# Closing of the softmax row sum in the global attention: the final add, the split into two parts and the row-sum matmuls spread over ticks, the add and the low-part subtraction moved to GpSimd

A Trainium2 kernel in Tile, reviewed for correctness before it was run.

## The reference

~~~python
import jax, jax.numpy as jnp
from jax import lax
import numpy as np
D_MODEL = 1024
BATCH = 1
SEQ = 128
DEPTH = 1
DEC_BATCH = 1
DEC_SEQ = 1024
PAST_LEN = 128
GRID_W = 64
HEAD_DIM = 64
N_HEADS_A = 8
N_KV_A = 2
N_HEADS_B = 8
N_KV_B = 2
WIDTH_A = N_HEADS_A * HEAD_DIM
WIDTH_B = N_HEADS_B * HEAD_DIM
MIX_WIDTH = WIDTH_A + WIDTH_B
KV_W_A = N_KV_A * HEAD_DIM
KV_W_B = N_KV_B * HEAD_DIM
SPLIT_SIZES = (WIDTH_A, KV_W_A, KV_W_A, WIDTH_A, WIDTH_B, KV_W_B, KV_W_B, WIDTH_B)
SPLIT_IDX = tuple(int(v) for v in np.cumsum(SPLIT_SIZES)[:-1])
IN_WIDTH = int(sum(SPLIT_SIZES))
Q_BLOCK = 128
WINDOW = 128
ROPE_THETA = 10000.0
EPS = 1e-6
NEG_INF = -1e30
kernel_name = "hybrid_parallel_gqa_window_diffusion_step"
def rmsnorm(x, gain):
    xf = x.astype(jnp.float32)
    y = xf * lax.rsqrt(jnp.mean(xf * xf, axis=-1, keepdims=True) + EPS)
    return (y * gain.astype(jnp.float32)).astype(x.dtype)
def modulation(cond, w_mod, b_mod):
    m = (jax.nn.silu(cond) @ w_mod + b_mod)[..., None, :]
    shift, scale, gate = jnp.split(m, 3, axis=-1)
    return shift, scale, gate
def axial_rope(n_tokens):
    rows = n_tokens // GRID_W
    row = jnp.repeat(jnp.arange(rows, dtype=jnp.float32), GRID_W)
    col = jnp.tile(jnp.arange(GRID_W, dtype=jnp.float32), rows)
    n_freq = HEAD_DIM // 4
    inv = ROPE_THETA ** (-jnp.arange(n_freq, dtype=jnp.float32) / n_freq)
    ar = row[:, None] * inv[None, :]
    ac = col[:, None] * inv[None, :]
    ang = jnp.concatenate([ar, ar, ac, ac], axis=-1)
    return jnp.cos(ang)[:, None, :], jnp.sin(ang)[:, None, :]
def apply_rope(x, cos, sin):
    xf = x.astype(jnp.float32)
    r1, r2, c1, c2 = jnp.split(xf, 4, axis=-1)
    rot = jnp.concatenate([-r2, r1, -c2, c1], axis=-1)
    return (xf * cos + rot * sin).astype(x.dtype)
def project(h, w_in, qn_a, kn_a, qn_b, kn_b):
    b, t, _ = h.shape
    p = h @ w_in
    q_a, k_a, v_a, g_a, q_b, k_b, v_b, g_b = jnp.split(p, SPLIT_IDX, axis=-1)
    q_a = rmsnorm(q_a.reshape(b, t, N_HEADS_A, HEAD_DIM), qn_a)
    k_a = rmsnorm(k_a.reshape(b, t, N_KV_A, HEAD_DIM), kn_a)
    v_a = v_a.reshape(b, t, N_KV_A, HEAD_DIM)
    q_b = rmsnorm(q_b.reshape(b, t, N_HEADS_B, HEAD_DIM), qn_b)
    k_b = rmsnorm(k_b.reshape(b, t, N_KV_B, HEAD_DIM), kn_b)
    v_b = v_b.reshape(b, t, N_KV_B, HEAD_DIM)
    return q_a, k_a, v_a, g_a, q_b, k_b, v_b, g_b
def sink_column(sink, kv, shape_prefix):
    s = sink.astype(jnp.float32).reshape(kv, -1)[:, :, None, None]
    return jnp.broadcast_to(s, shape_prefix + (1,))
def gqa_dense(q, k, v, sink=None):
    b, t, h, d = q.shape
    kv = k.shape[2]
    qg = q.reshape(b, t, kv, h // kv, d)
    s = jnp.einsum('btkgd,bskd->bkgts', qg, k).astype(jnp.float32) * (d ** -0.5)
    if sink is not None:
        s = jnp.concatenate([sink_column(sink, kv, s.shape[:-1]), s], axis=-1)
        p = jax.nn.softmax(s, axis=-1)[..., 1:]
    else:
        p = jax.nn.softmax(s, axis=-1)
    o = jnp.einsum('bkgts,bskd->btkgd', p.astype(v.dtype), v)
    return o.reshape(b, t, h * d)
def global_attn_latent(q, k_lat, v_lat, k_ctx, v_ctx):
    b, n, h, d = q.shape
    kv = k_lat.shape[2]
    g = h // kv
    k_all = jnp.concatenate([k_ctx, k_lat], axis=1)
    v_all = jnp.concatenate([v_ctx, v_lat], axis=1)
    nb = n // Q_BLOCK
    qb = q.reshape(b, nb, Q_BLOCK, kv, g, d).transpose(1, 0, 2, 3, 4, 5)
    def one_block(qblk):
        s = jnp.einsum('bqkgd,bskd->bkgqs', qblk, k_all).astype(jnp.float32) * (d ** -0.5)
        p = jax.nn.softmax(s, axis=-1).astype(v_all.dtype)
        return jnp.einsum('bkgqs,bskd->bqkgd', p, v_all)
    o = lax.map(one_block, qb)
    return o.transpose(1, 0, 2, 3, 4, 5).reshape(b, n, h * d)
def window_attn_latent(q, k_lat, v_lat, k_ctx, v_ctx, sink):
    b, n, h, d = q.shape
    kv = k_lat.shape[2]
    g = h // kv
    nb = n // Q_BLOCK
    pad = ((0, 0), (Q_BLOCK, Q_BLOCK), (0, 0), (0, 0))
    kp = jnp.pad(k_lat, pad).reshape(b, nb + 2, Q_BLOCK, kv, d)
    vp = jnp.pad(v_lat, pad).reshape(b, nb + 2, Q_BLOCK, kv, d)
    kband = jnp.concatenate([kp[:, :-2], kp[:, 1:-1], kp[:, 2:]], axis=2)
    vband = jnp.concatenate([vp[:, :-2], vp[:, 1:-1], vp[:, 2:]], axis=2)
    qb = q.reshape(b, nb, Q_BLOCK, kv, g, d)
    scale = d ** -0.5
    s_band = jnp.einsum('bnqkgd,bnskd->bnkgqs', qb, kband).astype(jnp.float32) * scale
    qpos = jnp.arange(Q_BLOCK)[:, None]
    kpos = jnp.arange(3 * Q_BLOCK)[None, :] - Q_BLOCK
    rel = kpos - qpos
    abs_j = (jnp.arange(nb) * Q_BLOCK)[:, None, None] + kpos[None]
    valid = (jnp.abs(rel)[None] <= WINDOW) & (abs_j >= 0) & (abs_j < n)
    s_band = jnp.where(valid[None, :, None, None], s_band, NEG_INF)
    s_ctx = jnp.einsum('bnqkgd,bskd->bnkgqs', qb, k_ctx).astype(jnp.float32) * scale
    n_ctx = k_ctx.shape[1]
    s = jnp.concatenate([sink_column(sink, kv, s_ctx.shape[:-1]), s_ctx, s_band], axis=-1)
    p = jax.nn.softmax(s, axis=-1).astype(v_lat.dtype)
    p_ctx = p[..., 1:1 + n_ctx]
    p_band = p[..., 1 + n_ctx:]
    o = (jnp.einsum('bnkgqs,bskd->bnqkgd', p_ctx, v_ctx)
         + jnp.einsum('bnkgqs,bnskd->bnqkgd', p_band, vband))
    return o.reshape(b, n, h * d)
def merge_out(o_a, g_a, o_b, g_b, w_out):
    return jnp.concatenate([o_a * jax.nn.silu(g_a), o_b * jax.nn.silu(g_b)], axis=-1) @ w_out
def setup_inputs(seed: int = 0) -> dict:
    key = jax.random.key(seed)
    ks = jax.random.split(key, 20)
    f32 = jnp.float32
    nrm = lambda k, shape, s: jax.random.normal(k, shape, f32) * s
    return {
        "x_prompt": nrm(ks[0], (BATCH, SEQ, D_MODEL), 1.0),
        "x_sample": nrm(ks[1], (DEC_BATCH, DEC_SEQ, D_MODEL), 1.0),
        "cache_k_a": nrm(ks[2], (DEC_BATCH, DEPTH, PAST_LEN, N_KV_A, HEAD_DIM), 1.0),
        "cache_v_a": nrm(ks[3], (DEC_BATCH, DEPTH, PAST_LEN, N_KV_A, HEAD_DIM), 1.0),
        "cache_k_b": nrm(ks[4], (DEC_BATCH, DEPTH, PAST_LEN, N_KV_B, HEAD_DIM), 1.0),
        "cache_v_b": nrm(ks[5], (DEC_BATCH, DEPTH, PAST_LEN, N_KV_B, HEAD_DIM), 1.0),
        "c": nrm(ks[6], (DEC_BATCH, D_MODEL), 1.0),
        "c_ctx": nrm(ks[7], (D_MODEL,), 1.0),
        "w_mod": nrm(ks[8], (DEPTH, D_MODEL, 3 * D_MODEL), 0.02),
        "b_mod": nrm(ks[9], (DEPTH, 3 * D_MODEL), 0.02),
        "norm_gain": 1.0 + nrm(ks[10], (DEPTH, D_MODEL), 0.02),
        "w_in": nrm(ks[11], (DEPTH, D_MODEL, IN_WIDTH), D_MODEL ** -0.5),
        "qn_a": 1.0 + nrm(ks[12], (DEPTH, HEAD_DIM), 0.02),
        "kn_a": 1.0 + nrm(ks[13], (DEPTH, HEAD_DIM), 0.02),
        "qn_b": 1.0 + nrm(ks[14], (DEPTH, HEAD_DIM), 0.02),
        "kn_b": 1.0 + nrm(ks[15], (DEPTH, HEAD_DIM), 0.02),
        "sink_b": nrm(ks[16], (DEPTH, N_HEADS_B), 0.5),
        "w_out": nrm(ks[17], (DEPTH, MIX_WIDTH, D_MODEL), MIX_WIDTH ** -0.5),
    }
def reference(x_prompt, x_sample, cache_k_a, cache_v_a, cache_k_b, cache_v_b, c, c_ctx,
              w_mod, b_mod, norm_gain, w_in, qn_a, kn_a, qn_b, kn_b, sink_b, w_out):
    n_lat = x_sample.shape[1]
    cos, sin = axial_rope(n_lat)
    xp = x_prompt
    xs = x_sample
    new_k_a, new_v_a, new_k_b, new_v_b = [], [], [], []
    for l in range(DEPTH):
        shift, scale, gate = modulation(c_ctx, w_mod[l], b_mod[l])
        h = rmsnorm(xp, norm_gain[l]) * (1.0 + scale) + shift
        q_a, k_a, v_a, g_a, q_b, k_b, v_b, g_b = project(h, w_in[l], qn_a[l], kn_a[l], qn_b[l], kn_b[l])
        o_a = gqa_dense(q_a, k_a, v_a)
        o_b = gqa_dense(q_b, k_b, v_b, sink_b[l])
        xp = xp + gate * merge_out(o_a, g_a, o_b, g_b, w_out[l])
        new_k_a.append(k_a)
        new_v_a.append(v_a)
        new_k_b.append(k_b)
        new_v_b.append(v_b)
        shift, scale, gate = modulation(c, w_mod[l], b_mod[l])
        h = rmsnorm(xs, norm_gain[l]) * (1.0 + scale) + shift
        q_a, k_a, v_a, g_a, q_b, k_b, v_b, g_b = project(h, w_in[l], qn_a[l], kn_a[l], qn_b[l], kn_b[l])
        q_a = apply_rope(q_a, cos, sin)
        k_a = apply_rope(k_a, cos, sin)
        q_b = apply_rope(q_b, cos, sin)
        k_b = apply_rope(k_b, cos, sin)
        o_a = global_attn_latent(q_a, k_a, v_a, cache_k_a[:, l], cache_v_a[:, l])
        o_b = window_attn_latent(q_b, k_b, v_b, cache_k_b[:, l], cache_v_b[:, l], sink_b[l])
        xs = xs + gate * merge_out(o_a, g_a, o_b, g_b, w_out[l])
    nk_a = jnp.stack(new_k_a, axis=1)
    nv_a = jnp.stack(new_v_a, axis=1)
    nk_b = jnp.stack(new_k_b, axis=1)
    nv_b = jnp.stack(new_v_b, axis=1)
    return (xp, xs, nk_a, nv_a, nk_b, nv_b)
_drawn_inputs = setup_inputs
def setup_inputs(seed=0):
    import zlib
    import numpy as np
    out = dict(_drawn_inputs(seed))
    spreads = {}
    factors = {'cache_k_a': 8.0,
     'cache_v_a': 8.0,
     'cache_k_b': 7.668,
     'cache_v_b': 6.31,
     'norm_gain': 3.059,
     'qn_a': 8.0,
     'kn_a': 2.791,
     'qn_b': 8.0,
     'kn_b': 3.039,
     'sink_b': 8.0}
    for name, (base, spread) in spreads.items():
        noise = np.random.default_rng([zlib.crc32(name.encode()), seed]).standard_normal(out[name].shape)
        drawn = base * np.exp(spread * noise) if base else spread * noise
        out[name] = __import__('jax').numpy.asarray(drawn.astype(out[name].dtype))
    for name, factor in factors.items():
        out[name] = (out[name] * factor).astype(out[name].dtype)
    return out
~~~

## The kernel before

This version passed the check below.

Parts that the change does not touch are left out, as marked.

~~~python
from contextlib import ExitStack
import numpy as np
import concourse.bass as bass
import concourse.tile as tile
from concourse import mybir
from concourse._compat import with_exitstack
F32 = mybir.dt.float32
F32R = mybir.dt.float32r
BF16 = mybir.dt.bfloat16
AF = mybir.ActivationFunctionType
ALU = mybir.AluOpType
AX = mybir.AxisListType
PSUM = bass.MemoryType.PSUM
DRAM = bass.MemoryType.DRAM
P = 128
D = 1024
KT = D // P
HD = 64
NT = 9
TOK = NT * P
NL = 8
GRID_W = 64
THETA = 10000.0
EPS = 1e-6
NEG = -1e30
CQ = {0: 0, 1: 1280}
CG = {0: 768, 1: 2048}
CKV = {0: 512, 1: 1792}
WRAW = 3
PROMPT_AT = 32
KS = (0, 1, 4, 5, 2, 3, 6, 7)
PL_DVE = (1, 2, 3)
SUMS_AT = 3
LAG = 3
LEAD = 4
EARLY = (0, 2)
LOADED = 4
NAT_AT = (0, 1, 2, 3)
NAT_FIRST = (0, 1, 2, 3)
MX_AT = (-4, -3, -2, -2, -1, 4, 5, 5, 7, 7, 8, 8)
MX_FIRST = (0, 1, 2, 2, 3, 4, 4, 5, 6, 6, 7, 8)
PH_DVE = 0
MX_END = 10
SPLIT_LAG = 2
WO_LATE = {12: 8, 13: 9, 11: 21, 14: 22, 15: 23}
WO_STEPS = ((0, 4, 4), (1, 5, 5), (2, 6), (3, 7), (4, 8, 6), (5, 9), (6, 11), (7, 12, 10), (8, 13), (9, 14), (10, 16))
TURN = 2
PUT_LOW = 2
QUERY_AT = (0, 2, 3, 6)
PAD = 2
SECOND_FROM = 5
WARM = (8, 4)
LOADLEAD = 5
OUTRATE = 2.5
PADRATE = 3
ADDED = (4, 9)
POOL_LO = ("gb",)
NOG = 5
PES = 3
GATE_LATE = 2
END_AT = (1, 4, 6, 9)
PROMPT_END = (2, 4, 5, 7)
QTS = 5
PROMPT_LEAD = 4
EX_AT = (2, 2, 5)
ROWS_AT = (1, 1, 4, 6)
KV_ORDER = [0] + list(range(1, NT))
GATE_AT = (3, 7)
QUERY_LAST = (0, 1, 2, 4)
CACHE_AT = 8
VC_AT = 6
ONES_AT = 14
KEY_AT = (1, 3, 4)
KEY_TURN = 3
KEYS = 3
AHEAD = 3
THIRDS = [(0, 512), (512, 768), (768, TOK)]
GROUP = (1, 2, 4)
def place(t):
    return (t - 1) % NT
def in_order(tc, engines=None):
    last = {}
    for ins in tc.nc.cur_bb.bb.instructions:
# ... lines 84 to 86 left out
        if e in last:
            tc.add_manual_dep(ins, last[e].name,
# ... lines 89 to 92 left out
def hybrid_step(ctx, tc, x_prompt, x_sample, cache_k_a, cache_v_a, cache_k_b, cache_v_b,
# ... lines 94 to 100 left out
    dram = ctx.enter_context(tc.tile_pool(name="dram", bufs=1, space=DRAM))
    q_dram = [[dram.tile([P, 1024], F32, name=f"qd{t}_{m}") for m in range(2)] for t in range(NT)]
    g_dram = dram.tile([16 * HD, TOK], F32, name="gd")
    gate_row = dram.tile([2, D], F32, name="gate_row")
    r_dram = [dram.tile([4, P], F32, name=f"rd{i}") for i in range(2 * NL)]
    agenda = {}
    now = [0]
    def later(n, f):
        agenda.setdefault(now[0] + n, []).append(f)
    def tick():
        now[0] += 1
        for f in agenda.pop(now[0], ()):
            f()
    ps = ctx.enter_context(tc.tile_pool(name="ps", bufs=1, space=PSUM))
    BANKS = {"A": 2, "B": 2, "C": 2, "D": 1, "E": 1}
    turn = {"mm": 0, "tr": 0}
    mm_tags = ["BAAB"]
    def bank(tag, name):
        return ps.tile([P, 512], F32, tag=tag, name=name, bufs=BANKS[tag])
# ... lines 120 to 125 left out
    cst = ctx.enter_context(tc.tile_pool(name="cst", bufs=1))
    ident_r = cst.tile([P, P], F32R, name="ident_r")
    ident_b = cst.tile([P, P], BF16, name="ident_b")
    few = ctx.enter_context(tc.tile_pool(name="few", bufs=1, side="right"))
    sink = few.tile([P, 8], F32, name="sink")
    nsink = few.tile([P, 8], F32, name="nsink")
    mhalf = few.tile([P, 8], F32, name="mhalf")
    nc.vector.memset(mhalf, -0.5)
    m_nat = [few.tile([P, 4], F32R, name=f"m_nat{i}") for i in range(2)]
    diag = few.tile([4, 4], F32, name="diag")
    few.tile([P, 8], F32, name="pad0")
    def rsqrt_mean(pool, ss, n, width, name):
        ms = pool.tile([P, width], F32, tag="ms", name=f"ms_{name}")
        nc.vector.tensor_scalar(ms, ss, 1.0 / n, EPS, op0=ALU.mult, op1=ALU.add)
        r = pool.tile([P, width], F32, tag="rs", name=f"rs_{name}")
        nc.gpsimd.tensor_tensor(r, ms, mhalf[:, :width], op=ALU.pow)
        return r
    p1 = ExitStack()
    hp = ctx.enter_context(tc.tile_pool(name="hT", bufs=1))
    h_tile = {}
    for i, (a, b) in enumerate(THIRDS):
        for lo in range(2):
            for c in range(0, KT, GROUP[i]):
                h_tile[lo, i, c] = hp.tile([P, GROUP[i], b - a], F32R, tag=f"h{lo}{i}{c}", name=f"h{lo}_{i}_{c}")
    def h_at(lo, i, k, to):
        c = k - k % GROUP[i]
        return h_tile[lo, i, c][:, k - c, to]
    def third(ts):
        for i, (a, b) in enumerate(THIRDS):
            if a <= ts.start and ts.stop <= b:
                return i, slice(ts.start - a, ts.stop - a)
    sm = p1.enter_context(tc.tile_pool(name="sm", bufs=1))
    gain4 = sm.tile([P, 4, HD], F32, name="gain4")
    gsw4 = sm.tile([P, 4, HD], F32, name="gsw4")
    a_mod = sm.tile([P, KT, 2], F32, name="a_mod")
    b_col = sm.tile([P, KT, 2], F32, name="b_col")
    silc = sm.tile([P, 16], F32, name="silc")
    sm.tile([P, 16], F32, name="pad1")
    wrp = p1.enter_context(tc.tile_pool(name="wr", bufs=WRAW))
    wp = p1.enter_context(tc.tile_pool(name="w", bufs=8))
    class Weights:
        def __init__(self, cols, tag):
            self.pools = [(wrp, WRAW)] * KT
            self.cols, self.tag, self.hi, self.lo, self.raw = cols, tag, [], [], []
        def load(self):
            k = len(self.raw)
# ... lines 172 to 174 left out
            raw = pool.tile([P, 512], F32, tag="raw", name=f"raw{self.tag}_{k}", bufs=bufs)
            o = 0
            for c0, n in self.cols:
                nc.sync.dma_start(raw[:, o : o + n], w_in[P * k : P * k + P, c0 : c0 + n])
                o += n
            self.raw.append(raw)
        def load_all(self):
            for _ in range(sum(n for _, n in set(self.pools))):
                self.load()
        def split(self, eng=None):
            k = len(self.hi)
            h = wp.tile([P, 512], F32R, tag="whi", name=f"whi{self.tag}_{k}")
            l = wp.tile([P, 512], F32R, tag="wlo", name=f"wlo{self.tag}_{k}")
            nc.scalar.copy(h, self.raw[k])
            eng = eng or (nc.gpsimd if self.tag in POOL_LO and k % 2 else nc.vector)
            eng.tensor_tensor(l, self.raw[k], h, op=ALU.subtract)
            self.hi.append(h)
            self.lo.append(l)
            self.load()
    W_QA = Weights([(CQ[0], 512)], "qa")
    W_QB = Weights([(CQ[1], 512)], "qb")
    W_GA = Weights([(CG[0], 512)], "ga")
    W_KV = Weights([(CKV[0], 256), (CKV[1], 256)], "kv")
    W_GB = Weights([(CG[1], 512)], "gb")
    def project(out, w, t, k):
        i, tok = third(slice(P * place(t), P * place(t) + P))
        nc.tensor.matmul(out, h_at(0, i, k, tok), w.hi[k], start=(k == 0), stop=False)
        nc.tensor.matmul(out, h_at(0, i, k, tok), w.lo[k], start=False, stop=False)
        nc.tensor.matmul(out, h_at(1, i, k, tok), w.hi[k], start=False, stop=(k == KT - 1))
    def gate_products(out, w, ch, ts, k, first=True, last=True, part=None):
        cs = slice(P * ch, P * ch + P)
        if part != 1:
            gate_high(out, w, cs, ts, k, first)
        if part != 0:
            i, to = third(ts)
            nc.tensor.matmul(out, w.hi[k][:, cs], h_at(1, i, k, to), start=False, stop=(k == KT - 1 and last))
    def gate_high(out, w, cs, ts, k, first):
        i, to = third(ts)
        nc.tensor.matmul(out, w.hi[k][:, cs], h_at(0, i, k, to), start=(k == 0 and first), stop=False)
        nc.tensor.matmul(out, w.lo[k][:, cs], h_at(0, i, k, to), start=False, stop=False)
    beside = [0.0, 0.0, []]
    def block(out, mm, nxt, end):
# ... lines 217 to 248 left out
    FIRST = [1, 2, 3, 4, 5, 6]
    with tc.tile_pool(name="st", bufs=2, side="right") as st:
        ident = st.tile([P, P], F32, name="ident", bufs=1)
        nc.sync.dma_start(ident, k_ident)
        nc.vector.tensor_copy(ident_r, ident)
        nc.vector.tensor_copy(ident_b, ident)
        nc.gpsimd.tensor_copy(diag, ident[0:4, 0:4])
        colt = st.tile([P, 48], F32, name="colt", bufs=1)
        nc.sync.dma_start(colt, cols)
        st.tile([P, 16], F32, name="pad3", bufs=1)
        wm = []
        def load_wm(j):
            w = st.tile([P, KT, 2, P], F32, tag="wm", name=f"wm{j}", bufs=3)
            for ks in (slice(0, 4), slice(4, 8)) if j == 0 else (slice(0, 8),):
                nc.sync.dma_start(w[:, ks], w_mod_ss[j][:, ks])
            wm.append(w)
        nc.scalar.activation(silc, colt[:, 0:16], AF.Silu)
        bsc1 = st.tile([P, 8], F32, name="bsc1", bufs=1)
        st.tile([P, 24], F32, name="pad4", bufs=1)
        nc.vector.tensor_scalar(bsc1, colt[:, 32:40], 1.0, None, op0=ALU.add)
        sil2 = silc.rearrange("p (c k) -> p k c", c=2)
        sil32 = st.tile([P, KT, 32], F32, name="sil32", bufs=1)
        nc.gpsimd.memset(sil32, 0.0)
        nc.vector.tensor_copy(sil32[:, :, 0:2], sil2)
        mrows, pmod = {}, {}
        def modulate_rows(j):
# ... lines 275 to 279 left out
            mrows[j] = st.tile([P, 256], F32, tag="mrows", name=f"mrows{j}")
            (nc.scalar.copy if j > 1 else nc.vector.tensor_copy)(mrows[j], pm[:, 0:256])
        def modulate(j):
            pm = pmod.pop(j)[:, 256:512]
# ... lines 284 to 286 left out
            m4 = st.tile([P, 2, 2], F32, tag="m4", name=f"m4_{j}")
            nc.vector.tensor_reduce(m4, pm.rearrange("p (s g c) -> p s c g", s=2, c=32)[:, :, 0:2, :], axis=AX.X,
                                    op=ALU.add)
            nc.vector.tensor_scalar(a_mod[:, j, :], m4[:, 0], bsc1[:, j : j + 1], colt[:, 16 + j : 17 + j],
                                    op0=ALU.add, op1=ALU.mult)
            nc.vector.tensor_scalar(b_col[:, j, :], m4[:, 1], colt[:, 24 + j : 25 + j], None, op0=ALU.add)
        xn, rx, px = {}, {}, {}
        xT = st.tile([P, KT, TOK], F32, name="xT", bufs=1)
        def load_x(t):
            xn[t] = st.tile([P, D], F32, tag="xn", name=f"xn{t}", bufs=4)
            nc.sync.dma_start(xn[t], x_tile[t])
        def squares(t):
            sq = st.tile([P, D], BF16, tag="sq", name=f"sq{t}", bufs=1)
            ss = st.tile([P, 1], F32, tag="ss", name=f"ss{t}")
            nc.scalar.activation(sq, xn[t], AF.Square, accum_out=ss)
            ms = st.tile([P, 1], F32, tag="ms", name=f"msx{t}")
            nc.gpsimd.tensor_scalar(ms, ss, 1.0 / D, EPS, op0=ALU.mult, op1=ALU.add)
            rx[t] = st.tile([P, 1], F32, tag="rs", name=f"rsx{t}", bufs=4)
            nc.gpsimd.tensor_tensor(rx[t], ms, mhalf[:, 0:1], op=ALU.pow)
        def scaled(t):
            nc.vector.tensor_scalar(xn[t], xn[t], rx.pop(t), None, op0=ALU.mult)
        def turned_tile(t, tags, between=None):
            for c in range(2):
# ... lines 310 to 312 left out
                for i in range(4):
                    k = 4 * c + i
                    nc.tensor.transpose(px[t, c][:, P * i : P * i + P], xn[t][:, P * k : P * k + P], ident)
        def keep(t, c, copy):
            at = slice(P * place(t), P * place(t) + P)
            copy(xT[:, 4 * c : 4 * c + 4, at], px.pop((t, c)).rearrange("p (k n) -> p k n", n=P))
        def modulated(j, t0, n, cond):
            w = P * n
# ... lines 321 to 323 left out
            hf = st.tile([P, 512], F32, tag="hf", name=f"hf{j}_{t0}", bufs=3)
            nc.scalar.activation(h_at(0, i, j, to), xT[:, j, dst], AF.Identity, scale=a, bias=b)
            nc.vector.tensor_scalar(hf[:, :w], xT[:, j, dst], a, b, op0=ALU.mult, op1=ALU.add)
            nc.gpsimd.tensor_tensor(h_at(1, i, j, to), hf[:, :w], h_at(0, i, j, to), op=ALU.subtract)
        for t in (1, 2, 3, 4):
            load_x(t)
# ... lines 330 to 349 left out
        def more():
            if second:
                modulated(*second.pop(0))
        copies = nc.scalar.copy, nc.vector.tensor_copy
        for t in (1, 2, 3, 4):
            squares(t)
# ... lines 356 to 364 left out
        keep(3, 0, copies[0])
        W_GA.split(nc.gpsimd)
        turned_tile(4, "AB", lambda: modulate(0))
        keep(4, 0, copies[0])
# ... lines 369 to 376 left out
        sg_tile.append(lambda n: st.tile([P, 512], F32, tag="sg", name=n))
        rest = {3: 7, 4: 8, 5: 0}
        for j in range(1, KT + 2):
# ... lines 380 to 433 left out
            if KT - 2 <= j < KT:
                raw = st.tile([P, KT, 2, P], F32, tag="wm", name=f"raw_qa{j}", bufs=3).rearrange(
# ... lines 436 to 460 left out
    def rope_products(pool, qn, nh, tab_c, tab_s, t, name, bufs=2):
        cb = tab_c[:, t - 1, :].unsqueeze(1).to_broadcast([P, nh, HD])
        ra = pool.tile([P, nh, HD], F32, tag="ra", name=f"ra_{name}", bufs=bufs)
        nc.vector.tensor_tensor(ra, qn, cb, op=ALU.mult)
        rb = pool.tile([P, nh, HD], F32, tag="rb", name=f"rb_{name}", bufs=bufs)
# ... lines 466 to 472 left out
    def rope_tables(pool, which, wait):
        out = []
        for n, src, g in (("tcos", k_cos, gain4), ("tsin", k_sin, gsw4)):
            tab = pool.tile([P, NL, HD], F32, name=f"{n}{which}", bufs=1)
            nc.sync.dma_start(tab, src)
            later(wait, lambda tab=tab, g=g: nc.vector.tensor_tensor(
                tab, tab, g[:, which, :].unsqueeze(1).to_broadcast([P, NL, HD]), op=ALU.mult))
            out.append(tab)
        return out
    with tc.tile_pool(name="qt", bufs=2, side="right") as qt:
        for w in (W_QB, W_KV):
            w.pools = [(qt, KT)] * KT
        sil32 = qt.tile([P, KT, 32], F32, name="sil32g", bufs=1)
# ... lines 486 to 499 left out
        def load_wg(i):
            n, b = divmod(i, 2)
            wg.append(qt.tile([P, 4, 512], F32, tag="wg", name=f"wg{i}"))
            nc.sync.dma_start(wg[i], w_mod_g[512 * b : 512 * b + 512, 512 * n : 512 * n + 512].rearrange(
                "(k p) n -> p k n", p=P))
        def query(pq, m, t, tabs, n=1):
# ... lines 506 to 508 left out
            def squares():
                sq = qt.tile([P, 8, HD], F32, tag="sq", name=f"sq{nm}")
                nc.scalar.activation(sq, pqv, AF.Square)
                ss = qt.tile([P, 8], F32, tag="ss", name=f"ss{nm}")
                nc.vector.tensor_reduce(ss, sq, axis=AX.X, op=ALU.add)
                v["r"] = rsqrt_mean(qt, ss, HD, 8, nm)
            def scale():
                qn = qt.tile([P, 8, HD], F32, tag="qn", name=f"qn{nm}")
# ... lines 517 to 520 left out
            def rotated():
                qf = qt.tile([P, 4, 2, HD], F32, tag="qf", name=f"qf{nm}", bufs=3)
                out = qf.rearrange("p h g d -> p g h d")
                pair = lambda a: a.rearrange("p (g h) d -> p g h d", g=2)
                if t:
                    nc.vector.tensor_tensor(out, *(pair(a) for a in v["rot"]), op=ALU.add)
                else:
                    nc.vector.tensor_tensor(
# ... lines 529 to 531 left out
            def turned():
# ... lines 533 to 536 left out
                qo = [qt.tile([P, 512], F32R, tag=f"qo{i}", name=f"qo{i}{nm}") for i in range(2)]
                nc.scalar.copy(qo[0], ptq)
                put(qo[0], 0)
                later(1, lambda: low(ptq, qo))
            def low(ptq, qo):
                nc.vector.tensor_tensor(qo[1], ptq, qo[0], op=ALU.subtract)
                later(PUT_LOW, lambda: put(qo[1], 1))
            def put(part, i):
                for g in range(2):
                    nc.scalar.dma_start(q_dram[t][m][64 * i : 64 * i + 64, 512 * g : 512 * g + 512],
                                       part[64 * g : 64 * g + 64].bitcast(F32))
            for d, f in zip(QUERY_LAST if (m, t) == (1, 0) else QUERY_AT, (squares, scale, rotated, turned)):
                later(n + d, f)
        tabs = {0: rope_tables(qt, 0, 2)}
        for m in range(2):
            w, nxt = ((W_QA, W_QB), (W_QB, W_KV))[m]
            ts = list(range(1, NT)) + [0]
            for t in ts:
# ... lines 555 to 557 left out
                if (m, t) in ((0, ts[-2]), (1, ts[GATE_AT[0]])):
# ... lines 559 to 561 left out
                    if n == 0:
                        bgt = qt.tile([34, 512], F32, name="bg", bufs=1)
                    bg.append(bgt[32 * n : 32 * n + 2])
                    nc.sync.dma_start(bg[n], b_mod[:, 2 * D + 512 * n : 2 * D + 512 * n + 512].to_broadcast([2, 512]))
                if t == ts[-2]:
# ... lines 567 to 572 left out
        vc = wrp.tile([P, 512], F32, tag="raw", name="vc")[:, 0:256].rearrange("p (m g d) -> p m g d", m=2, g=2)
# ... lines 574 to 577 left out
        for t in KV_ORDER[:AHEAD]:
            pk = bank_mm(f"pk{t}")
            block(pk, lambda k: project(pk, W_KV, t, k), None, False)
            pks.append(pk)
        while agenda:
            tick()
    kv = ctx.enter_context(tc.tile_pool(name="kv", bufs=1, side="right"))
    kha = kv.tile([P, 2, 9, P], F32R, name="kha")
    kla = kv.tile([68, 2, 9, P], F32R, name="kla")
    khb = kv.tile([P, 2, 12, P], F32R, name="khb")
    klb = kv.tile([P, 2, 12, P], F32R, name="klb")
    khp = kv.tile([P, 4, P], F32R, name="khp")
    klp = kv.tile([P, 4, P], F32R, name="klp")
    v_hi = kv.tile([P, 2, 20, 2, HD], F32R, name="v_hi")
    ones_v = kv.tile([P, HD], F32R, name="ones_v")
    POS = [0, 2, 3, 5, 6, 8, 9, 11]
    def window(t):
        return (0 if t == 1 else POS[t - 2]), (12 if t == NL else POS[t] + 1)
    def split_values(src, j):
        nc.vector.tensor_tensor(v_hi[:, :, j : j + 2, 1, :], src, v_hi[:, :, j : j + 2, 0, :], op=ALU.subtract)
    with tc.tile_pool(name="kt", bufs=2) as kt:
        W_GB.pools[WRAW : WRAW + 2] = [(kt, 2)] * 2
        sg_tile.append(lambda n: kt.tile([P, 512], F32, tag="kh", name=n, bufs=KEYS))
        later(4, lambda: nc.gpsimd.tensor_scalar(ones_v, gain4[:, 0, :], 0.0, 1.0, op0=ALU.mult, op1=ALU.add))
        ones = ident_r.bitcast(F32)[64:68].unsqueeze(1)
        for out, n in ((kla[64:68].rearrange("p g b n -> p (g b) n"), 18), (klp[64:68, 0:2], 2)):
            later(ONES_AT, lambda out=out, n=n: nc.vector.tensor_scalar(
                out, ones.to_broadcast([4, n, P]), 0.0, 1.0, op0=ALU.mult, op1=ALU.add))
        tabs = []
        for n, src in (("kcos", k_cos), ("ksin", k_sin)):
            tabs.append(kt.tile([P, NL, HD], F32, name=n, bufs=1))
# ... lines 609 to 611 left out
        def put_keys(k2, blk, idx, nm, n):
            def turned():
# ... lines 614 to 618 left out
                if blk < 0:
                    nc.scalar.copy(khp, p4)
                    low = [(klp[0:64, 0:2], p4[0:64, 0:2], khp[0:64, 0:2]), (klp[:, 2:4], p4[:, 2:4], khp[:, 2:4])]
                else:
                    nc.scalar.copy(kha[:, :, blk, :], p4[:, 0:2])
                    low = [(kla[0:64, :, blk, :], p4[0:64, 0:2], kha[0:64, :, blk, :])]
                    if blk == 0:
                        for g in range(2):
                            four = p4[:, 2 + g].unsqueeze(1).to_broadcast([P, 4, P])
                            nc.scalar.copy(khb[:, g, 1::3, :], four)
                            low.append((klb[:, g, 1::3, :], four, khb[:, g, 1::3, :]))
                    else:
                        at = POS[blk - 1]
                        nc.scalar.copy(khb[:, :, at, :], p4[:, 2:4])
                        low.append((klb[:, :, at, :], p4[:, 2:4], khb[:, :, at, :]))
                later(1, lambda: [nc.vector.tensor_tensor(*a, op=ALU.subtract) for a in low])
            later(n + KEY_TURN, turned)
        def put_values(src, t):
            j = 2 * t if t else 18
            nc.scalar.copy(v_hi[:, :, j : j + 2, 0, :], src)
            later(1, lambda: split_values(src, j))
        def key(pk, t, idx):
# ... lines 641 to 643 left out
            def squares():
                sq = kt.tile([P, 2, 2, HD], F32, tag="sq", name=f"sq{nm}", bufs=1)
                nc.scalar.activation(sq, pkv[:, :, 0], AF.Square)
                ss = kt.tile([P, 4], F32, tag="ss", name=f"ss{nm}")
                nc.vector.tensor_reduce(ss, sq.rearrange("p m g d -> p (m g) d"), axis=AX.X, op=ALU.add)
                v["r"] = rsqrt_mean(kt, ss, HD, 4, nm)
                put_values(pkv[:, :, 1], t)
                if t == 0:
                    vn = kt.tile([P, 4, HD], F32, name="vn", bufs=1).rearrange("p (m g) d -> p m g d", m=2)
                    nc.scalar.copy(vn, pkv[:, :, 1])
                    for m in range(2):
                        nc.sync.dma_start((new_v_a, new_v_b)[m][0, 0], vn[:, m])
            def scale():
                kn = kt.tile([P, 4, HD], F32, tag="kn", name=f"kn{nm}", bufs=1)
# ... lines 658 to 665 left out
            def final():
                k2 = kt.tile([P, 4, 2, HD], F32, tag="kh", name=f"k2{nm}", bufs=KEYS)
                if t:
                    nc.vector.tensor_tensor(k2, *(two(a) for a in v["rot"]), op=ALU.add)
                else:
                    nc.vector.tensor_copy(k2, two(v["kn"]))
# ... lines 672 to 674 left out
                tick_now()
            for d, f in zip(KEY_AT, (squares, scale, final)):
                later(d, f)
        def tick_now():
            for f in agenda.pop(now[0], ()):
                f()
        def cached():
            k2 = kt.tile([P, 4, 2, HD], F32, tag="kh", name="k2c", bufs=KEYS)
            nc.scalar.copy(k2, two(kc))
            put_keys(k2, 0, 0, "c", 0)
            tick_now()
        later(CACHE_AT, cached)
        later(VC_AT, lambda: nc.scalar.copy(v_hi[:, :, 0:2, 0, :], vc))
        later(VC_AT + 1, lambda: split_values(vc, 0))
        for n, t in enumerate(KV_ORDER):
# ... lines 690 to 699 left out
        later(1, lambda: sg_tile.append(lambda n: wrp.tile([P, 512], F32, tag="raw", name=n)))
# ... lines 701 to 703 left out
    qs = ctx.enter_context(tc.tile_pool(name="qs", bufs=2, side="right"))
    qs.tile([P, 8], F32, name="pad2", bufs=1)
    qp = ctx.enter_context(tc.tile_pool(name="qp", bufs=2, side="right"))
    units = [(t, m, g) for t in range(1, NT) for g in range(2) for m in range(2)]
    units[PROMPT_AT:PROMPT_AT] = [(0, m, g) for g in range(2) for m in range(2)]
    NU = len(units)
# ... lines 710 to 712 left out
    def u_load(i):
        t, m, g = units[i]
        more = i % QTS > 3
        qt_ = (qp2[0] if more else qp).tile([P, 512], F32R, tag="qt", name=f"qt{i}", bufs=QTS - 4 if more else 4)
        nc.sync.dma_start(qt_.bitcast(F32), q_dram[t][m][:, 512 * g : 512 * g + 512])
        qtile[i] = qt_
    def max_items(i):
        t, m, g = units[i]
        out = []
        def item(h, b):
            if h == 0 and b == 0:
                mxtile[i] = qs.tile([P, 4, 3], F32, tag="mx", name=f"mx{i}", bufs=3)
# ... lines 725 to 735 left out
        def finish():
            qb_ = qp.tile([68, 512], F32R, tag="qb", name=f"qb{i}", bufs=2)
# ... lines 738 to 741 left out
            if t > 0:
                m4 = qs.tile([P, 4], F32, tag="m4", name=f"m4{i}", bufs=3)
# ... lines 744 to 754 left out
        for h in range(4 if t else 1):
            for b in range(3 if t > 0 else 1):
                out.append(lambda h=h, b=b: item(h, b))
        return out, finish
    def weight_items(i):
        t, m, g = units[i]
        v = {}
        def small(name):
            return qs.tile([P, 4], F32, tag=name, name=f"{name}{i}")
        def first(n):
            if t:
                penat[i] = qp2[0].tile([P, 4, 512], F32, tag="pen", name=f"pen{i}")[:, :, 0:n]
            else:
                penat[i] = w3.tile([P, 512], F32, tag="pe", name=f"pen{i}", bufs=PES).rearrange(
# ... lines 769 to 774 left out
        def item(h):
# ... lines 776 to 784 left out
            nc.vector.tensor_tensor_reduce(s, s, mask[:, m0 : m0 + n], -1.0, nsink[:, 4 * g + h : 4 * g + h + 1],
                                           op0=ALU.add, op1=ALU.min, accum_out=v["nm"][:, h : h + 1])
            later(1, lambda: exp(h, s, -1.0))
        def prompt():
# ... lines 789 to 799 left out
        def finish():
            nc.gpsimd.tensor_tensor(v["ex"], v["nm"], sink[:, 4 * g : 4 * g + 4], op=ALU.add)
            if t:
                later(EX_AT[0], sinks)
# ... lines 804 to 811 left out
        def total():
            nc.gpsimd.tensor_tensor(v["sum"], v["sum"], v["ex"], op=ALU.add)
        def divide():
            nc.vector.reciprocal(v["inv"], v["sum"])
# ... lines 816 to 821 left out
            later(ROWS_AT[2], rows)
            later(ROWS_AT[3], lambda: nc.gpsimd.tensor_tensor(sgl[i], sgl[i], v["rows"], op=ALU.mult))
        def turned():
            v["pt"] = bank("A", f"pti{i}")[0:4, 0:P]
            nc.tensor.transpose(v["pt"], v["inv"], ident_r.bitcast(F32))
        def put():
            iv = spare[0:4, 512 : 512 + P]
            nc.scalar.copy(iv, v["pt"])
            nc.sync.dma_start(r_dram[i // 2], iv)
        def rows():
# ... lines 832 to 837 left out
    STAGE = {0: (1, 0, 7), 1: (0, 0, 7), 2: (1, 0, 6), 3: (0, 0, 6), 4: (1, 0, 7), 5: (0, 0, 7), 6: (1, 0, 7),
             7: (0, 1, 6), 8: (1, 1, 6), 9: (1, 1, 4), 10: (0, 1, 6)}
    def h_slot(lo, i, c, name):
        t = hp.tile([P, GROUP[i], THIRDS[i][1] - THIRDS[i][0]], F32R, tag=f"h{lo}{i}{c}", name=name)
        return t.rearrange("p k n -> p (k n)")
    def load_wo(i, pool=None):
# ... lines 844 to 846 left out
        else:
            wo_raw[i] = pool.tile([P, 512], F32, tag="yt", name=f"wraw{i}")
        nc.sync.dma_start(wo_raw[i], w_out[P * k : P * k + P, 512 * n : 512 * n + 512])
    def wo_place(lo, i):
        if i < 8:
            return h_slot(lo, 0, i, f"wo{lo}_{i}")
        if i < 12:
            return h_slot(lo, 1, 2 * (i - 8), f"wo{lo}_{i}")
        a, o = divmod(4 * lo + i - 12, 3)
        if a not in wo_big:
            wo_big[a] = h_slot(a // 2, 2, 4 * (a % 2), f"wo_big{a}")
        return wo_big[a][:, 512 * o : 512 * o + 512]
    def split_wo(i):
        raw = wo_raw.pop(i)
        hi, lo = (wo_place(j, i) for j in range(2))
        wo_parts[i] = hi, lo
        nc.vector.tensor_copy(hi, raw)
        (nc.gpsimd if i % 2 else nc.vector).tensor_tensor(lo, raw, hi, op=ALU.subtract)
    mask = qp.tile([P, 512], BF16, name="mask", bufs=1)
    mask32 = wrp.tile([P, 512], F32, tag="raw", name="mask32")
# ... lines 867 to 892 left out
    qp2.append(ctx.enter_context(tc.tile_pool(name="qp2", bufs=1, side="right")))
    w3 = ctx.enter_context(tc.tile_pool(name="w3", bufs=4, side="right"))
# ... lines 895 to 899 left out
    ogp = ctx.enter_context(tc.tile_pool(name="ogp", bufs=NOG, side="right"))
    w2 = ctx.enter_context(tc.tile_pool(name="w2", bufs=2, side="right"))
    acc_tile = [w2.tile([P, 512], F32, name=f"acc{c}", bufs=1) for c in range(2)]
# ... lines 903 to 914 left out
    def load_gate(i):
        if i < NU:
            t, m, g = units[i]
            sgl[i] = w2.tile([P, 2, P], F32, tag="sgl", name=f"sgl{i}")
            h0 = HD * (8 * m + 4 * g)
            nc.sync.dma_start(
                sgl[i], g_dram[h0 : h0 + 4 * HD, P * place(t) : P * place(t) + P].rearrange("(c p) n -> p c n", p=P))
    def parts_tiles(i, b):
        return [w3.tile([P, 512], F32R, tag=n, name=f"{n}{i}_{b}") for n in ("ph", "pl")]
    def scores(i, b, blk):
        t, m, g = units[i]
        s = bank("B", f"st{i}_{b}")
        ph, pl = parts_tiles(i, b)
        if m == 1:
            o = P * blk[0]
            for h in range(4):
                nc.tensor.transpose(s[:, P * h : P * h + P], penat[i][:, h, o : o + P], ident_r.bitcast(F32))
            nc.scalar.copy(ph, s)
            later(1, lambda: nc.vector.tensor_tensor(pl, s, ph, op=ALU.subtract))
            return ph, pl
        kh, kl = blk[0]
        nc.tensor.matmul(s, kh, qtile[i], start=True, stop=False)
        nc.tensor.matmul(s, kl, qbtile[i], start=False, stop=True)
        pe = w3.tile([P, 512], F32, tag="pe", name=f"pe{i}_{b}", bufs=PES)
        nc.scalar.activation(pe, s, AF.Exp)
        if i == 0 and b < PH_DVE:
            nc.vector.tensor_copy(ph, pe)
        else:
            nc.scalar.copy(ph, pe)
        if b in PL_DVE:
            later(1, lambda: nc.vector.tensor_tensor(pl, pe, ph, op=ALU.subtract))
        else:
            nc.gpsimd.tensor_tensor(pl, pe, ph, op=ALU.subtract)
        if t == 0:
            later(2, lambda: row_sums(i, ph, pl))
        else:
            later(1, lambda: add_up(i, b, pe))
        return ph, pl
    adding, scaled = {}, {}
    def add_up(i, b, pe):
        c = b >= ADDED[0]
        eng = (nc.gpsimd, nc.vector)[c]
        if b in (0, ADDED[0]):
            adding[i, c] = pe
            return
        acc = acc_tile[c]
        eng.tensor_tensor(acc, adding[i, c], pe, op=ALU.add)
        adding[i, c] = acc
        if b < 8:
            return
        nc.vector.tensor_tensor(acc, acc, adding[i, 0], op=ALU.add)
        hi, lo = parts_tiles(i, 9)
        later(1, lambda: nc.scalar.copy(hi, acc))
        later(2, lambda: nc.vector.tensor_tensor(lo, acc, hi, op=ALU.subtract))
        later(SUMS_AT, lambda: row_sums(i, hi, lo))
    def row_sums(i, *parts):
        ss = bank("A", f"ss{i}")
        for j, a in enumerate(parts):
            nc.tensor.matmul(ss[0:HD], ones_v, a, start=(j == 0), stop=(j == 1))
        iv = w2.tile([P, 2 * P], F32, tag="iv", name=f"iv{i}", bufs=1)
        def inverse():
            for s in range(2):
                h = slice(HD * s, HD * s + HD)
                nc.scalar.activation(iv[h].rearrange("p (c n) -> p c n", c=2),
                                     ss[0:HD].rearrange("p (c s n) -> p s c n", s=2, n=P)[:, s], AF.Ln)
            nc.scalar.activation(iv, iv, AF.Exp, scale=-1.0)
            if t:
                scale()
        def scale():
            nc.gpsimd.tensor_tensor(sgl[i], sgl[i], iv.rearrange("p (c n) -> p c n", c=2), op=ALU.mult)
        t = units[i][0]
        if t == 0:
            scaled[i] = scale
        later(1, inverse)
    def values(i, b, last, blk, ph, pl):
        t, m, g = units[i]
        _, vh = blk
        if b == 0:
            pvb[i] = bank("C", f"pv{i}")
        pv = pvb[i]
        two = vh.rearrange("p s d -> p (s d)")
        nc.tensor.matmul(pv, two, ph, start=(b == 0), stop=False)
        nc.tensor.matmul(pv, two, pl, start=False, stop=last)
        if not last:
            return
        v = {}
        def inverse():
            v["rs"] = w2.tile([64, 512], F32, tag="rs", name=f"rs{i}", bufs=1)
            nc.scalar.copy(v["rs"], pv[64:128, :])
        def gated():
            rs = v["rs"]
            o = 768 + 256 * (i % 3)
            of = spare[:, o : o + 256].rearrange("p (c n) -> p c n", c=2)
            pvv = pv[0:64, :].rearrange("p (c s n) -> p c s n", s=2, n=P)
            srv = rs.rearrange("p (c s n) -> p c s n", s=2, n=P)
            for s in range(2):
                nc.vector.tensor_tensor(of[64 * s : 64 * s + 64], pvv[:, :, s, :], srv[:, :, s, :],
                                        op=ALU.add)
            if i in scaled:
                scaled[i]()
            nc.gpsimd.tensor_tensor(of, of, sgl.pop(i), op=ALU.mult)
            later(GATE_LATE, lambda: load_gate(i + 2))
            v["of"] = of
        def parts():
# ... lines 1019 to 1021 left out
            oh = ogp.tile([P, 2, P], F32R, tag="ogh", name=f"ogh{i}")
            ol = ogp.tile([P, 2, P], F32R, tag="ogl", name=f"ogl{i}")
            nc.scalar.copy(oh, v["of"])
            og[t, 2 * m + g] = oh, ol
            later(1, lambda: nc.gpsimd.tensor_tensor(ol, v["of"], oh, op=ALU.subtract))
        ends = END_AT if t else PROMPT_END
        for n, f in zip(ends, (inverse, gated, parts)):
            later(n, f)
        if m == 1:
            later(ends[3], lambda: outq.extend(out_items(t, g)))
    po, yt, gt = {}, {}, {}
    def load_sum(t, n):
        hs = slice(512 * n, 512 * n + 512)
        yt[n] = w2.tile([P, 512], F32, tag="yt", name=f"yt{t}_{n}")
        nc.sync.dma_start(yt[n], x_tile[t][:, hs])
        gt[n] = gate[n]
        if t == 0:
            gt[n] = w3.tile([P, 512], F32, tag="pe", name=f"gt{n}", bufs=PES)
            nc.sync.dma_start(gt[n], gate_row[1:2, hs].to_broadcast([P, 512]))
    def out_items(t, g):
        last = t == units[-1][0]
        def mm(n, k, p):
# ... lines 1044 to 1048 left out
            oh, ol = (a[:, k % 2, :] for a in og[t, k // 2])
            a, lo = ((oh, 0), (oh, 1), (ol, 0))[p]
            nc.tensor.matmul(po[n], a, wo_parts[KT * n + k][lo], start=(k == KS[0] and p == 0),
                             stop=(k == KS[-1] and p == 2))
            if n == 1 and k % 2 == 1 and p == 2:
                held[0] -= 1
            if k == KS[-1] and p == 2:
                for q in (slice(0, 256), slice(256, 512)) if last and n else (slice(0, 512),):
                    nc.vector.tensor_tensor(po[n][:, q], po[n][:, q], gt[n][:, q], op=ALU.mult)
                    nc.vector.tensor_tensor(yt[n][:, q], po[n][:, q], yt[n][:, q], op=ALU.add)
                    nc.sync.dma_start(y_tile[t][:, 512 * n + q.start : 512 * n + q.stop], yt[n][:, q])
        ks = KS[4 * g : 4 * g + 4]
# ... lines 1061 to 1063 left out
    for i in range(NU):
        start.append(len(slots))
        bl = blocks(*units[i])
        slots += [(i, b, b == len(bl) - 1, blk) for b, blk in enumerate(bl)]
        slots += [None] * (PAD - len(bl))
    due = {}
    def put(s, f):
        due.setdefault(s, []).append(f)
    for i, (t, m, g) in enumerate(units):
        if i in EARLY:
# ... lines 1074 to 1084 left out
        if i >= LOADED:
            first = max(start[i - QTS + 1] - 1, at[0] - LOADLEAD, 0)
            assert first < at[0] or first == 0, (i, first, at)
            put(first, lambda i=i: u_load(i))
        for s, f in zip(at, items):
            put(s, f)
        put(end, done)
# ... lines 1092 to 1094 left out
    for s in range(len(slots) + LAG + PROMPT_END[3]):
        tick()
        if s < len(slots):
            live.append((slots[s], slots[s] and scores(slots[s][0], slots[s][1], slots[s][3])))
        for n, at in WO_LATE.items():
            if s == at:
# ... lines 1101 to 1142 left out
_INS = ["x_prompt", "x_sample", "cache_k_a", "cache_v_a", "cache_k_b", "cache_v_b", "cols", "w_mod_ss", "w_mod_g",
        "b_mod", "w_in", "qn_a", "kn_a", "qn_b", "kn_b", "sink_b", "w_out"]
_OUTS = [((1, 128, 1024), "float32"), ((1, 1024, 1024), "float32")] + [((1, 1, 128, 2, 64), "float32")] * 4
def kernel(**inputs):
# ... lines 1147 to 1156 left out
    for name, a in given.items():
        a = _np.ascontiguousarray(a)
        arrays[f"in_{name}_dram"] = a
        args.append(nc.dram_tensor(f"in_{name}_dram", a.shape, _mybir.dt.from_np(a.dtype), kind="ExternalInput").ap())
    for i, (shape, dtype) in enumerate(_OUTS):
        dt = _mybir.dt.from_np(_np.dtype(dtype))
        args.append(nc.dram_tensor(f"out_{i}_dram", shape, dt, kind="ExternalOutput").ap())
# ... lines 1164 to 1168 left out
~~~

## The change

For each global-attention unit, the exponentials of nine key blocks are added up in two chains, one on GpSimd and one on VectorE. The change moves the joining add and the low-part subtraction from VectorE to GpSimd, to relieve VectorE at the end of a unit. It spreads the four closing steps (join, high part, low part, row-sum matmuls) over ticks given by one tuple, `SUMS_AT`. The high and low tiles are now requested only when the high part is written.

~~~diff
--- before.py
+++ after.py
@@ -29,9 +29,9 @@
 WRAW = 3
 PROMPT_AT = 32
 KS = (0, 1, 4, 5, 2, 3, 6, 7)
 PL_DVE = (1, 2, 3)
-SUMS_AT = 3
+SUMS_AT = (0, 1, 2, 4)
 LAG = 3
 LEAD = 4
 EARLY = (0, 2)
 LOADED = 4
@@ -961,13 +961,18 @@
         eng.tensor_tensor(acc, adding[i, c], pe, op=ALU.add)
         adding[i, c] = acc
         if b < 8:
             return
-        nc.vector.tensor_tensor(acc, acc, adding[i, 0], op=ALU.add)
-        hi, lo = parts_tiles(i, 9)
-        later(1, lambda: nc.scalar.copy(hi, acc))
-        later(2, lambda: nc.vector.tensor_tensor(lo, acc, hi, op=ALU.subtract))
-        later(SUMS_AT, lambda: row_sums(i, hi, lo))
+        hi = []
+        def whole():
+            nc.gpsimd.tensor_tensor(acc, acc, adding[i, 0], op=ALU.add)
+        def high():
+            hi.append(parts_tiles(i, 9))
+            nc.scalar.copy(hi[0][0], acc)
+        def low():
+            nc.gpsimd.tensor_tensor(hi[0][1], acc, hi[0][0], op=ALU.subtract)
+        for n, f in zip(SUMS_AT, (whole, high, low, lambda: row_sums(i, *hi[0]))):
+            later(n, f)
     def row_sums(i, *parts):
         ss = bank("A", f"ss{i}")
         for j, a in enumerate(parts):
             nc.tensor.matmul(ss[0:HD], ones_v, a, start=(j == 0), stop=(j == 1))
~~~

## The check

The check is the build for the chip, then a run in the instruction-level simulator with its race detector on. The run must end, and the outputs must be finite and agree with the reference within bounds. The ways it can end:

A. it passes
B. a data race: two accesses to the same memory (SBUF, PSUM or DRAM) that nothing orders, a PSUM bank conflict among them
C. a semaphore race: a wait that different increments can meet, or an increment or clear that is not ordered with a wait and can change what the wait sees
D. deadlock or hang: instructions wait on each other for ever, whether the build finds the cycle, the simulator stops, or the run times out
E. NaN or inf turns up in an output or on the way
F. wrong values: finite, but they differ from the reference by more than the check allows
G. a read of memory that was never written or still holds another tile's data, or an access out of bounds
H. the build refuses the kernel: no space, an operand or instruction that the hardware rules do not allow, or a check of the builder such as low-precision accumulation
I. the chip stops the program with an error

## The review, before the run

**Least trusted place: the first entry of `SUMS_AT`.**
- The scheduler is `later(n, f)`, which does `agenda.setdefault(now[0] + n, []).append(f)`, and `tick()`, which does `now[0] += 1` and then `for f in agenda.pop(now[0], ()): f()`.
- `add_up` itself is an agenda entry, from `later(1, lambda: add_up(i, b, pe))`. While it runs, the list for the current `now[0]` has already been popped.
- `later(0, whole)` therefore makes a fresh list under the current tick. The next `tick()` increments first and pops the next key, so that list is never visited.
- The older code knows this limit: `tick_now()` pops `agenda[now[0]]` again, and the visible calls follow `put_keys`. No visible line of the main loop calls it, and the other visible agenda offsets in that phase are 1 or more.

**What is lost.**
- `whole` is the only instruction that joins the chains: `acc += adding[i, 0]`. With `ADDED[0] = 4`, `acc_tile[0]` holds blocks 0 to 3 and `acc_tile[1]` holds blocks 4 to 8.
- `high`, `low` and `row_sums` (offsets 1, 2, 4) still run, on `acc_tile[1]` alone. The denominator lacks four of nine blocks for all 16 latent global units.
- No read is uninitialised, because `acc_tile[1]` was written at b = 5 to 8.

**Size of the error.**
- The cached keys sit in block 0 of `kha`. Assuming `blocks` lists them in order, they fall in the lost chain.
- Query norm is about 64 (`qn_a` × 8). Cached-key scores have deviation about 64·8·8/8/8 = 64, so the maximum of 128 is near 165.
- Latent keys (`kn_a` × 2.79) have deviation about 22. The maximum over blocks 4 to 8 is near 70.
- The row maximum is subtracted before `AF.Exp`, so the remaining sum is about e^-95, with a spread of tens in the exponent. In many of the 8192 rows it is zero or subnormal.
- `inverse` takes `AF.Ln`, then `AF.Exp` with `scale=-1.0`. The second exponent exceeds 88.7 in roughly half the rows and overflows to inf. For a zero sum, Ln should give -inf; "ScalarE: Activation LUTs" in the Trainium skill records +Inf→+Inf for exp.
- inf then enters `sgl[i]` and `of`. `oh` is inf and `ol` = inf − inf is NaN, which the output matmuls carry into the sample output.

**Checked and found safe.**
- Closures: `i`, `acc` and the list `hi` are per call. `hi[0]` is filled at +1, before its uses at +2 and +4.
- Engines: the moved operations touch SBUF only. The Pool subtraction into F32R matches the existing `pl` form.
- `ph` slots (4): with S the slot of block 8, `hi` is written at tick S+2 and read by `row_sums` at S+5. Three score tiles (S+2 to S+4) come between, and the fourth, at S+5, follows the matmuls.
- `pl` slots (4): `lo` is written at tick S+3. The fourth later `pl` is that of S+5, after `row_sums`.
- Gate order: `inverse` and `scale` run at S+6. `values` of the last block is at S+3, and `gated` with `sgl.pop(i)` is at S+7. One tick of margin remains.
- `acc_tile` reuse: the next global unit reaches its own b = 1 and b = 5 well after these reads, and Tile tracks the hazards.
- Bank A: `ss` moves one tick later. Three allocations of A in one tick could block PE against ACT, but the hidden users cannot be counted.
- The prompt units do not go through `add_up`.
- Loop end: `LAG + PROMPT_END[3]` covers the last prompt unit, so a trailing `while agenda` is not needed. If one existed it would spin for ever on the stale keys; an emptiness assertion would stop the build.

A 0.08, B 0.01, C 0.01, D 0.06, E 0.60, F 0.17, G 0.01, H 0.05, I 0.01

Forecast: E

## The result

The version produced NaN or inf.

~~~text
NonfiniteError: dt.float32@ss0_3590_set:[[512, 64], [256, 2], [1, 128]]_acted has 8768 nonfinite elements, 53.515625%
~~~

## The repair

A later version passed the same check. Against the failing version:

~~~diff
--- before.py
+++ after.py
@@ -24,19 +24,19 @@
 EPS = 1e-6
 NEG = -1e30
 CQ = {0: 0, 1: 1280}
 CG = {0: 768, 1: 2048}
 CKV = {0: 512, 1: 1792}
 WRAW = 3
 PROMPT_AT = 32
 KS = (0, 1, 4, 5, 2, 3, 6, 7)
 PL_DVE = (1, 2, 3)
-SUMS_AT = (0, 1, 2, 4)
+SUMS_AT = (1, 2, 4)
 LAG = 3
 LEAD = 4
 EARLY = (0, 2)
 LOADED = 4
 NAT_AT = (0, 1, 2, 3)
 NAT_FIRST = (0, 1, 2, 3)
 MX_AT = (-4, -3, -2, -2, -1, 4, 5, 5, 7, 7, 8, 8)
 MX_FIRST = (0, 1, 2, 2, 3, 4, 4, 5, 6, 6, 7, 8)
 PH_DVE = 0
@@ -964,19 +964,20 @@
             return
         hi = []
         def whole():
             nc.gpsimd.tensor_tensor(acc, acc, adding[i, 0], op=ALU.add)
         def high():
             hi.append(parts_tiles(i, 9))
             nc.scalar.copy(hi[0][0], acc)
         def low():
             nc.gpsimd.tensor_tensor(hi[0][1], acc, hi[0][0], op=ALU.subtract)
-        for n, f in zip(SUMS_AT, (whole, high, low, lambda: row_sums(i, *hi[0]))):
+        whole()
+        for n, f in zip(SUMS_AT, (high, low, lambda: row_sums(i, *hi[0]))):
             later(n, f)
     def row_sums(i, *parts):
         ss = bank("A", f"ss{i}")
         for j, a in enumerate(parts):
             nc.tensor.matmul(ss[0:HD], ones_v, a, start=(j == 0), stop=(j == 1))
         iv = w2.tile([P, 2 * P], F32, tag="iv", name=f"iv{i}", bufs=1)
         def inverse():
             for s in range(2):
                 h = slice(HD * s, HD * s + HD)
~~~

## Which parts matter

Each of these was run through the same check:

- only the part of the repair at lines 33 to 33 (from `SUMS_AT = (0, 1, 2, 4)`) of the failing version: gave wrong values ("output 0 (1, 128, 1024): relative error 3.763e-06 (under 2e-2 is asked for); farthest at (0, 42, 383): 0.3059423565864563 for 0.3061026930809021 / output 1 (1, 1024, 1024): relative error 8.897e-02 (under 2e-2 is asked for); farthest at (0, 412, 736): -23.296960830688477 for -9.358545303344727 / output 2 (1, 1, 128, 2, 64): relative error 5.121e-07 (under 2e-2 is asked for); farthest at (0, 0, 99, 1, 1): -4.903204441070557 for -4.903197288513184")
- only the part of the repair at lines 973 to 973 (from `for n, f in zip(SUMS_AT, (whole, high, low, lambda: row_sums(i, *hi[0]`) of the failing version: was refused by the build ("IndexError: list index out of range /   line 1171, in kernel: hybrid_step(tc, *args) /   line 1102, in hybrid_step: tick()")

## Why

**The fault.** The changed loop hands the joining add to the agenda with offset 0:
- `SUMS_AT = (0, 1, 2, 4)`
- `for n, f in zip(SUMS_AT, (whole, high, low, lambda: row_sums(i, *hi[0]))):` followed by `later(n, f)`.

`add_up` is itself an agenda entry, queued by `later(1, lambda: add_up(i, b, pe))`. While it runs, `agenda.pop(now[0], ())` has already removed the list for the current tick. `later(0, whole)` therefore makes a new list under the same key. The next `tick()` first does `now[0] += 1`, so it looks under the next key and does not come back to the old one. `tick_now()` would pop the old key again, but no printed line of the main loop calls it. `whole` is never called and its add is never put into the program.

**What remains.** With `ADDED = (4, 9)`, `acc_tile[0]` holds blocks 0 to 3 and `acc_tile[1]` holds blocks 4 to 8. `high`, `low` and `row_sums` still run, but on `acc_tile[1]` alone, so the denominator covers five of nine blocks.

**How the message arises.** `ss0` is the row-sum bank of unit 0, which is (1, 0, 0), a global unit. The pattern `[[512, 64], [256, 2], [1, 128]]` is the view that the `AF.Ln` activation in `inverse` reads: 64 × 256 = 16384 elements. 8768 of them is 53.515625 percent, and 8768 / 64 = 137 whole columns. `ones_v` puts the same sum on all 64 partitions, so 137 of the 256 columns in that view (two heads of 128 queries each, half of the bank) had a sum whose logarithm is not finite.

The likely reason is a sum of zero. The cache feeds block 0 of `kha`, which falls in the lost chain if `blocks`, whose body is not printed, lists the blocks in that order. Cached keys carry a factor of 8, latent keys one of 2.791, and queries one of 8. Where a cached key is the row maximum, all 640 remaining scores can lie so far below it that every `AF.Exp` result underflows. The message names the `AF.Ln` step, before the second `AF.Exp` and before any output.

**What the repair does.** It calls `whole()` directly inside `add_up` and gives only the three later steps to `SUMS_AT = (1, 2, 4)`. The joining add is issued again, so this cures the fault rather than hiding it. The two edits need each other, as the runs of parts show:
- The tuple alone: `zip` pairs three offsets with four functions. `whole`, `high` and `low` get 1, 2 and 4, and `row_sums` is dropped. The latent global units are then never divided by their sum. Output 1 is finite but wrong (8.897e-02), while output 0 is right, because the prompt units do not use `add_up`: those with m = 0 call `row_sums` from `scores`.
- The loop alone: the offsets stay (0, 1, 2, 4), so `high` gets 0 and `low` gets 1. `low` reads `hi[0]` while `hi` is still empty, and the build reports "IndexError: list index out of range" under `tick()`. This is the most direct evidence that an entry queued at offset 0 does not run.

**Not involved.** The move of the add and the subtraction to GpSimd, the late request for `parts_tiles(i, 9)`, and the offsets 1, 2 and 4 for `high`, `low` and `row_sums` are all unchanged in the version that passed.

**Not settled.** The message does not say whether the bad values are -inf or NaN, nor whether the sums were exact zeros or subnormals treated as zero.

## On a chip

It would do harm on a chip too: the joining add is missing from the program itself, so the latent global units would be normalised by a sum that lacks blocks 0 to 3. This rests on the code; what the chip's `AF.Ln` returns for a zero sum is not shown, but a finite result there would still be a wrong denominator.

## The review in hindsight

The review found the fault. The deciding step was to ask when `add_up` runs: "While it runs, the list for the current `now[0]` has already been popped." From that it followed that `later(0, whole)` is never visited and that the denominator lacks four of nine blocks. The run of the loop edit alone confirms the lost entry.

The choice between NaN or inf and finite wrong values came from working out the scales of the inputs. The sum was put near e^-95 with a wide spread, which is consistent with 137 of 256 columns being nonfinite.

One detail differed in emphasis. The review wrote that "The second exponent exceeds 88.7 in roughly half the rows and overflows to inf", making the later `AF.Exp` the main source. The tool stopped one step earlier, at `AF.Ln`, so the run neither confirms nor refutes the overflow in the second `AF.Exp`. The review did name the earlier path too, zero sums giving -inf. The letter does not change.

## What to carry to other kernels

When code defers work through a tick-driven agenda, check whether offset 0 is legal from inside an entry: if the current list is popped before its entries run and nothing pops that key again, that work is dropped, and the agenda itself raises no error. Run a step that belongs to the current tick directly. When functions and offsets are paired with `zip`, count both sides, because the longer one is cut silently. A missing term in a softmax denominator can end in inf or NaN rather than in a small error, so work out the input scales before choosing between the two.
